# A change to a kernel

A Trainium2 kernel in Tile. Each change is traced through the code before it is run; then its result is given, and at the end why.

## The inputs

From the reference program:

~~~python
D_MODEL = 1024
BATCH = 1
SEQ = 256
DEPTH = 1
HEAD_DIM = 64
NSA_HEADS = 8
NSA_KV_GROUPS = 2
NSA_REP = NSA_HEADS // NSA_KV_GROUPS
CMP_BLOCK = 32
CMP_STRIDE = 16
CMP_HIDDEN = 128
SLC_BLOCK = 64
SLC_TOP = 16
NSA_WINDOW = 512
NSA_QBLOCK = 64
FORCE_SCORE = 1.0e4
DIL_CONFIGS = ((128, 1), (512, 4), (2048, 16))
DIL_GROUPS = 3
DIL_HEADS_PER_GROUP = 4
DIL_HEADS = DIL_GROUPS * DIL_HEADS_PER_GROUP
DIL_QBLOCK = 128
D_FF = 2816
CONV_WIDTH = 3
RMS_EPS = 1e-6
NEG_INF = -1e30
D_IN = (NSA_HEADS * HEAD_DIM + 6 * NSA_KV_GROUPS * HEAD_DIM + 3 * NSA_HEADS
        + 3 * DIL_HEADS * HEAD_DIM + 2 * D_MODEL)
kernel_name = "hybrid_nsa_dilated_gated_merge"
_drawn_inputs = setup_inputs
def setup_inputs(seed: int = 0) -> dict:
    key = jax.random.key(seed)
    ks = jax.random.split(key, 20)
    f = jnp.float32
    dh = HEAD_DIM
    def nrm(k, shape, scale):
        return jax.random.normal(k, shape, f) * scale
    return {
        "x": jax.random.normal(ks[0], (BATCH, SEQ, D_MODEL), f),
        "g_mix": 1.0 + nrm(ks[1], (DEPTH, D_MODEL), 0.01),
        "w_in": nrm(ks[2], (DEPTH, D_MODEL, D_IN), D_MODEL ** -0.5),
        "pe_cmp_k": nrm(ks[3], (DEPTH, CMP_BLOCK, dh), 0.1),
        "w_cmp_k1": nrm(ks[4], (DEPTH, CMP_BLOCK * dh, CMP_HIDDEN), (CMP_BLOCK * dh) ** -0.5),
        "w_cmp_k2": nrm(ks[5], (DEPTH, CMP_HIDDEN, dh), CMP_HIDDEN ** -0.5),
        "pe_cmp_v": nrm(ks[6], (DEPTH, CMP_BLOCK, dh), 0.1),
        "w_cmp_v1": nrm(ks[7], (DEPTH, CMP_BLOCK * dh, CMP_HIDDEN), (CMP_BLOCK * dh) ** -0.5),
        "w_cmp_v2": nrm(ks[8], (DEPTH, CMP_HIDDEN, dh), CMP_HIDDEN ** -0.5),
        "w_proj_nsa": nrm(ks[9], (DEPTH, NSA_HEADS * dh, D_MODEL), (NSA_HEADS * dh) ** -0.5),
        "w_proj_dil": nrm(ks[10], (DEPTH, DIL_HEADS_PER_GROUP * dh, D_MODEL), (DIL_HEADS_PER_GROUP * dh) ** -0.5),
        "w_out": nrm(ks[11], (DEPTH, D_MODEL, D_MODEL), D_MODEL ** -0.5),
        "g_ffn": 1.0 + nrm(ks[12], (DEPTH, D_MODEL), 0.01),
        "w_up": nrm(ks[13], (DEPTH, D_MODEL, 2 * D_FF), D_MODEL ** -0.5),
        "conv_w": nrm(ks[14], (DEPTH, CONV_WIDTH, D_FF), CONV_WIDTH ** -0.5),
        "conv_b": nrm(ks[15], (DEPTH, D_FF), 0.01),
        "w_down": nrm(ks[16], (DEPTH, D_FF, D_MODEL), D_FF ** -0.5),
        "g_final": 1.0 + nrm(ks[17], (D_MODEL,), 0.01),
    }
def setup_inputs(seed=0):
    import zlib
    import numpy as np
    out = dict(_drawn_inputs(seed))
    spreads = {}
    factors = {'g_mix': 8.0,
     'pe_cmp_k': 8.0,
     'pe_cmp_v': 9.743,
     'g_ffn': 30.866,
     'conv_b': 41.613,
     'g_final': 33.064}
    for name, (base, spread) in spreads.items():
        noise = np.random.default_rng([zlib.crc32(name.encode()), seed]).standard_normal(out[name].shape)
        drawn = base * np.exp(spread * noise) if base else spread * noise
        out[name] = __import__('jax').numpy.asarray(drawn.astype(out[name].dtype))
    for name, factor in factors.items():
        out[name] = (out[name] * factor).astype(out[name].dtype)
    return out
~~~

## The kernel

This version passes the check below. Parts that the changes do not touch are left out, as marked.

~~~python
from contextlib import ExitStack
import numpy as np
import concourse.bass as bass
import concourse.bacc as bacc
import concourse.masks as masks
import concourse.tile as tile
from concourse import mybir
from concourse.bass_utils import run_bass_kernel_spmd
F32 = mybir.dt.float32
F32R = mybir.dt.float32r
I32 = mybir.dt.int32
AF = mybir.ActivationFunctionType
OP = mybir.AluOpType
PSUM = bass.MemoryType.PSUM
S = 256
D = 1024
DFF = 2816
NF = DFF // 256
DIN = 5656
LAG = 2
FIRST_ITEM = 9
CHUNKS = (1, 1, 1, 1, 2, 2)
HALF = 1120
SHARED = {25: 1024, 26: 1024}
EPS = 1e-6
BIG = 1e30
UW = 2240
SLOPE_A = [float(s) for s in (2.0 ** (-8.0 * np.arange(1, 9) / 8)).astype(np.float32)]
SLOPE_B = [float(s) for s in (2.0 ** (-8.0 * np.arange(1, 13) / 12)).astype(np.float32)]
DIL = [((0, 0), (2, 0)), ((1, 0), (0, 1)), ((2, 1), (1, 1)), ((0, 2), (2, 2)), ((1, 2), (0, 3)), ((2, 3), (1, 3))]
INS = ["x", "g_mix", "w_in", "pe_cmp_k", "w_cmp_k1", "w_cmp_k2", "pe_cmp_v", "w_cmp_v1", "w_cmp_v2",
       "w_proj_nsa", "w_proj_dil", "w_out", "g_ffn", "w_up", "conv_w", "conv_b", "w_down", "g_final"]
def blocks(w):
    def kc(m, *rng):
        m = m.reshape(m.shape[0] // 128, 128, m.shape[1]).transpose(1, 0, 2)
        return np.concatenate([m[:, :, c0:c1] for c0, c1 in rng], axis=2)
    wi, wu, wd = w["w_in"][0], w["w_up"][0], w["w_down"][0]
    b = [kc(wi, (512, 768), (768, 896), (1024, 1152)), kc(wi, (896, 1024), (1152, 1304)), None, None]
    for i in range(2):
        b[2 + i] = kc(wi, *[(h * 64, h * 64 + 64) for h in (2 * i, 2 * i + 4, 2 * i + 1, 2 * i + 5)])
    for c in (1304, 2072):
        cols = [(c + (4 * g + s) * 64, c + (4 * g + s) * 64 + 64) for pair in DIL for g, s in pair]
        b += [kc(wi, *cols[i:i + 4]) for i in (0, 4, 8)]
    b[6:6] = [kc(w["w_cmp_v1"][0], (0, 128))]
    b[5:5] = [kc(w["w_cmp_k1"][0], (0, 128))]
    b += [kc(wi, (c, c + 256)) for c in range(2840, DIN, 256)]
    pn = w["w_proj_nsa"][0].reshape(2, 4, 64, D).transpose(1, 0, 2, 3).reshape(512, D)
    b += [kc(pn, (0, 512)), kc(w["w_proj_dil"][0], (0, D)), kc(pn, (512, 1024))]
    b += [kc(w["w_out"][0], (c, c + 256)) for c in range(0, D, 256)]
    for j in range(NF + LAG):
        if j < NF:
            b += [kc(wu, (c, c + 256)) for c in (j * 256, DFF + j * 256)]
        if j >= LAG:
            b.append(kc(wd[(j - LAG) * 256:(j - LAG + 1) * 256], (0, D)))
    return [m.reshape(128, -1) for m in b]
def small(w):
    def t(v):
        return v.reshape(-1, 128).T
    return np.concatenate([t(w["g_mix"]), t(w["g_ffn"]), t(w["conv_b"]), t(w["conv_w"]), t(w["pe_cmp_k"]),
                           t(w["pe_cmp_v"]), w["w_cmp_k2"][0], w["w_cmp_k2"][0], w["w_cmp_v2"][0]], axis=1)
def first_units(w):
    x = w["x"][0].T.reshape(8, 128, S).transpose(1, 0, 2)
    f = np.concatenate([x, blocks(w)[0].reshape(128, 8, 512)], axis=2)
    g = w["g_mix"].reshape(-1, 128).T
    out = [np.concatenate([f[:, 0, :512], g], axis=1), f[:, 0, 512:]] + [f[:, k] for k in range(1, 8)]
    return np.concatenate([c.reshape(-1) for c in out])
class Unit:
    def __init__(self, n, mm, evac=None, split=None, pre=None, o=0):
        self.n, self.mm, self.evac, self.split, self.pre, self.o = n, mm, evac, split, pre, o
        self.raw = self.hi = self.lo = None
def build(ctx, tc, a, out):
    nc = tc.nc
    V, A, P, T = nc.vector, nc.scalar, nc.gpsimd, nc.tensor
    const = ctx.enter_context(tc.tile_pool(name="const", bufs=1))
    wraw = ctx.enter_context(tc.tile_pool(name="wraw", bufs=3))
    wsp = ctx.enter_context(tc.tile_pool(name="wsp", bufs=3))
    ps = ctx.enter_context(tc.tile_pool(name="ps", bufs=2, space=PSUM))
    ctx.enter_context(tc.manual_schedule())
    def pd(shape, tag="d"):
        return ps.tile([128] + shape, F32, name="ps_" + tag, tag=tag, bufs=1 if tag == "s" else 2)
    xT = const.tile([128, 8, S], F32, name="xT")
    sm_ = const.tile([128, 328], F32, name="small")
    ident = const.tile([128, 128], F32, name="ident")
    masks.make_identity(nc, ident)
    cst = const.tile([128, 4], F32, name="cst")
# ... lines 86 to 90 left out
    def split_tiles(u):
        u.hi = wsp.tile([128, UW], F32R, name="whi", tag="hi")
        u.lo = wsp.tile([128, UW], F32R, name="wlo", tag="lo")
    def split_hi(u, c0=0, c1=None):
        c1 = c1 or u.n
        A.activation(u.hi[:, u.o + c0:u.o + c1], u.raw[:, c0:c1], AF.Copy)
    def split_lo(u, c0=0, c1=None, eng=None):
        c1 = c1 or u.n
        (eng or V).tensor_sub(u.lo[:, u.o + c0:u.o + c1], u.raw[:, c0:c1], u.hi.bitcast(F32)[:, u.o + c0:u.o + c1])
    def split_range(u, c0, c1):
        split_hi(u, c0, c1)
        split_lo(u, c0, c1)
    def hi_of(i):
        if 2 <= i < len(units):
            split_tiles(units[i])
            (units[i].split or (split_hi, split_lo))[0](units[i])
    def lo_of(i):
        if 2 <= i < len(units):
            if i == 27:
                split_lo(units[i], 1024, 2048, P)
                return
            if i in SHARED:
                split_lo(units[i], 0, SHARED[i])
                split_lo(units[i], SHARED[i], 2048, P)
                return
            if i == NFIRST + 1:
                split_lo(units[i], 0, 1024)
                split_lo(units[i], 1024, 2048)
                return
            (units[i].split or (split_hi, split_lo))[1](units[i])
    def load_range(u, c0, c1, q=None):
        (q or nc.sync).dma_start(u.raw[:, c0:c1], bass.AP(tensor=a["wts"].tensor, offset=a["wts"].offset + u.off + c0,
                                                          ap=[[u.n, 128], [1, c1 - c0]]))
    def load_unit(u):
        u.raw = wraw.tile([128, UW], F32, name="raw", tag="raw")
        load_range(u, 0, u.n)
    def parts(groups, w_stationary=True, start=True, stop=True):
        banks = set()
        kick = rt.pop("kick", None)
        if kick:
            (wh, _, xh, _), po = groups[0][2][0], groups[0][1]
            l, r = (wh, xh) if w_stationary else (xh, wh)
            po = pd([64], kick) if len(kick) == 1 else po[:, :64]
            T.matmul(po, l, r[:, :64], start=True, stop=True, skip_group_check=True)
        for (bank, po, ks) in groups:
            for (wh, wl, xh, xl) in ks:
                for x in (xh, xl):
                    l, r = (wh, x) if w_stationary else (x, wh)
                    T.matmul(po, l, r, start=start and bank not in banks, stop=False, skip_group_check=True)
                    banks.add(bank)
        for (bank, po, ks) in groups:
            for n, (wh, wl, xh, xl) in enumerate(ks):
                l, r = (wl, xh) if w_stationary else (xh, wl)
                T.matmul(po, l, r, start=False, stop=stop and n == len(ks) - 1, skip_group_check=True)
    def w3(u, k):
        n = u.n // k
        return (u.hi[:, u.o:u.o + u.n].rearrange("p (k c) -> p k c", k=k),
                u.lo[:, u.o:u.o + u.n].rearrange("p (k c) -> p k c", k=k))
    hTh = const.tile([128, 8, S], F32R, name="hTh")
    hTl = const.tile([128, 8, S], F32R, name="hTl")
    tiny = const.tile([128, 16], F32, name="tiny")
    G2, CB, peT = sm_[:, 8:16], sm_[:, 16:38], sm_[:, 104:136]
    w2k, w2v = sm_[:, 136:264], sm_[:, 264:328]
    def CW(w, t):
        return sm_[:, 38 + 22 * w + t:39 + 22 * w + t]
    def split_x(kt, x, g):
        A.activation(hTh[:, kt], x, AF.Copy, scale=g[:, kt:kt + 1])
        V.scalar_tensor_tensor(hTl[:, kt], x, g[:, kt:kt + 1], hTh.bitcast(F32)[:, kt],
                               op0=OP.mult, op1=OP.subtract)
    def mean_sq(acc, tag):
        p = pd([2], tag)
        for t in range(2):
            T.matmul(p[:, t:t + 1], acc[:, t * 128:(t + 1) * 128], inv_d, start=True, stop=True)
        return p
    def rstd_of(p, name):
        rs = tiny[:, 4:6]
        A.activation(rs, p, AF.Identity, bias=epsc)
        P.tensor_tensor(out=rs, in0=rs, in1=nhalf, op=OP.pow)
        return rs
    def rows_of(rs, name, tag):
        p = pd([S], tag)
        for t in range(2):
            T.matmul(p[:, t * 128:(t + 1) * 128], rs[:, t:t + 1].to_broadcast([128, 128]), ident,
                     start=True, stop=True)
        R = const.tile([128, S], F32, name=name)
        A.activation(R, p, AF.Copy)
        return R
    def bc(R, n):
        return R[:, None, :].to_broadcast([128, n, R.shape[-1]])
    st = ExitStack()
    att = st.enter_context(tc.tile_pool(name="att", bufs=1))
    gates = att.tile([128, 2, 24], F32, name="gates")
    qa = att.tile([128, 4, S], F32, name="qa", tag="qa")
    oah = att.tile([128, 4, S], F32R, name="oah")
    oal = att.tile([128, 4, S], F32R, name="oal")
    KH = att.tile([128, 2, 2, S], F32R, name="KH")
    KL = att.tile([128, 2, 2, S], F32R, name="KL")
    xn = [att.tile([128, D], F32, name="xn", tag=t, bufs=n) for t, n in (("E", 2), ("PT", 3))]
    scB = att.tile([128, 16], F32, name="scB")
    first = [att.tile([128, n * 768 + 8 * (t == "QS")], F32, name="first", tag=t)
             for n, t in zip(CHUNKS, ("QS", "MA", "qb", "MB", "kb", "vb"))]
    M = {}
    def mixer_tiles():
        M["QS"] = att.tile([128, 8, S], F32R, name="QS", tag="QS")
        for n in ("qb", "kb"):
            M[n] = att.tile([128, 6, S], F32, name=n, tag=n)
        M["vb"] = att.tile([128, 2, 3, 256], F32, name="vb", tag="vb")
    Vn = att.tile([128, 2, 280], F32, name="Vn")
    OB = {}
    rt = {}
    def mmT(u, tiles, k, xh, xl, tag="d"):
        p = pd([len(tiles), S], tag)
        wh, wl = w3(u, k)
        parts([(0, p[:, i], [(wh[:, kt, c * 128:c * 128 + 128], wl[:, kt, c * 128:c * 128 + 128], xh[:, kt], xl[:, kt])
                             for kt in range(k)]) for i, c in enumerate(tiles)])
        return p
    def mm_plain(u, tag="d"):
        u.p = mmT(u, [0, 1], 8, hTh, hTl, tag)
    def mm_chunks(chunks, hooks=(), order=(0, 1, 2)):
        def f(u):
# ... lines 211 to 214 left out
            for n in chunks:
                for q, o in enumerate(order):
                    l, r = ((wh, hTh), (wl, hTh), (wh, hTl))[o]
                    for i in range(2):
                        for kt in range(k0, k0 + n):
                            T.matmul(u.p[:, i], l[:, kt, i * 128:i * 128 + 128], r[:, kt],
                                     start=kt == 0 and i == 0 and q == 0, stop=kt == 7 and q == 2,
                                     skip_group_check=True)
                k0 += n
                if k0 in hk:
                    hk[k0]()
        return f
    def mm_nat(u, n):
        wh, wl = w3(u, 8)
        if 2 * n <= 512:
            p = pd([2, n])
            u.p = [p[:, 0], p[:, 1]]
        else:
            p = pd([2, 512], "s")
            u.p = [p[:, 0, :n], p[:, 1, :n]]
        parts([(t if 2 * n > 512 else 0, u.p[t],
                [(wh[:, kt], wl[:, kt], hTh[:, kt, t * 128:t * 128 + 128], hTl[:, kt, t * 128:t * 128 + 128])
                 for kt in range(8)]) for t in range(2)], False)
    xr = {}
    def xc_tile():
        xr["XC"] = att.tile([128, 4, 8, 65], F32R, name="XC", tag="MB")
        V.memset(xr["XC"].bitcast(F32)[:, :, :, 64], 0.0)
    def ev_cmp(u):
        R = rt["R"]
        t = att.tile([128, 2, 2, 128], F32, name="E", tag="E", bufs=2)
        f = att.tile([128, 4, 256], F32, name="PT", tag="PT", bufs=3)
# ... lines 246 to 258 left out
    def split_cmp(i):
        f, XC = xr["f"][:, 2 * i:2 * i + 2].rearrange("p a (c m) -> p a m c", m=8), xr["XC"][:, 2 * i:2 * i + 2]
        A.activation(XC[:, :, :, 0:32], f, AF.Copy)
        V.tensor_sub(XC[:, :, :, 32:64], f, XC.bitcast(F32)[:, :, :, 0:32])
# ... lines 263 to 265 left out
        def part(v, qs, k0, n):
            u = units[v]
            wh, wl = w3(u, 8)
            for q in qs:
                l, r = ((wh, hTh), (wh, hTl), (wl, hTh))[q]
                for i in range(2):
                    for kt in range(k0, k0 + n):
                        T.matmul(u.p[:, i], l[:, kt, i * 128:i * 128 + 128], r[:, kt],
                                 start=kt == 0 and i == 0 and q == 0, stop=kt == 7 and q == 2,
                                 skip_group_check=True)
# ... lines 276 to 280 left out
    def ev_k(to, lo, n=2, scale=None):
        def f(u):
            dst = M[to] if isinstance(to, str) else to
            if scale is None:
                V.tensor_tensor(out=dst[:, lo:lo + n], in0=u.p, in1=bc(rt["R"], n), op=OP.mult)
            else:
                V.scalar_tensor_tensor(dst[:, lo:lo + n], u.p, scale, bc(rt["R"], n), op0=OP.mult, op1=OP.mult)
        return f
    def mm_third(u):
        p = pd([2, 512], "s")
        u.p = [p[:, 0, :280], p[:, 1, :280]]
        wh, wl = w3(u, 8)
        for half in range(2):
            parts([(t, u.p[t],
                    [(wh[:, kt], wl[:, kt], hTh[:, kt, t * 128:t * 128 + 128], hTl[:, kt, t * 128:t * 128 + 128])
                     for kt in range(4 * half, 4 * half + 4)]) for t in range(2)], False,
                  start=half == 0, stop=half == 1)
            if half == 0:
                rt["R"] = rows_of(rt["rs"], "R", "o")
    def ev_ka(u):
        k = att.tile([128, 2, S], F32, name="E", tag="E", bufs=2)
        V.tensor_tensor(out=k, in0=u.p, in1=bc(rt["R"], 2), op=OP.mult)
        xr["k"] = k
        for g in range(2):
            A.activation(KH[g * 64:g * 64 + 64, g], k[g * 64:g * 64 + 64], AF.Copy)
    def split_keys():
        k = xr["k"]
        for g in range(2):
            h = slice(g * 64, g * 64 + 64)
            A.activation(KH[64 - g * 64:128 - g * 64, g], k[h], AF.Copy)
            V.tensor_sub(KL[h, g], k[h], KH.bitcast(F32)[h, g])
    units.append(Unit(2048, lambda u: None, ev_ka))
    def w1_parts(u, i):
        dst = (u.hi, u.lo)[i]
        r = u.raw[:, i * 1024:i * 1024 + 1024].rearrange("p (m c) -> p m c", m=8)
        return [x[:, :2048].rearrange("p (m h c) -> p m h c", m=8, h=2) for x in (dst, dst.bitcast(F32))] + [r]
    def w1_hi(u):
        for i in range(2):
            d, _, r = w1_parts(u, i)
            A.activation(d[:, :, 0], r, AF.Copy)
    def w1_lo(u):
        for i in range(2):
            d, h, r = w1_parts(u, i)
            V.tensor_sub(d[:, :, 1], r, h[:, :, 0])
    def mm_w1(i):
        def f(u):
            if i == 0:
                rt["ph"] = pd([2, 2, 128])
            p = rt["ph"]
            for m in range(16):
                w = (u.hi, u.lo)[m // 8][:, :2048].rearrange("p (m c) -> p m c", m=8)
                x = xr["XC"][:, 2 * i + m // 8, m % 8, m // 8:m // 8 + 64]
                T.matmul(p[0:64, i].rearrange("p h c -> p (h c)"), x, w[:, m % 8], start=m == 0, stop=m == 15,
                         skip_group_check=True)
        return f
    def ev_v(u):
        for t in range(2):
            A.activation(Vn[:, t, :], u.p[t], AF.Copy, scale=rt["rs"][:, t:t + 1])
    def gates_of():
        A.activation(gates, Vn[:, :, 256:280], AF.Exp, scale=-1.0)
        V.tensor_scalar(gates, gates, 1.0, None, op0=OP.add)
        V.reciprocal(gates, gates)
    units.append(Unit(2240, mm_third, ev_v))
    def q_parts(i):
        for g in range(2):
            h = slice(g * 64, g * 64 + 64)
            o = slice(64 - g * 64, 128 - g * 64)
            for j in (2 * i, 2 * i + 1):
                q, f = g * 4 + j, 1.0 / SLOPE_A[g * 4 + j]
                A.activation(M["QS"][h, q], qa[h, j], AF.Copy, scale=f)
                V.scalar_tensor_tensor(M["QS"][o, q], qa[h, j], f, M["QS"].bitcast(F32)[h, q],
                                       op0=OP.mult, op1=OP.subtract)
    def ev_qb(lo):
        def f(u):
            for i in range(2):
                V.scalar_tensor_tensor(M["qb"][:, lo + i], u.p[:, i], scB[:, lo + i:lo + i + 1], rt["R"],
                                       op0=OP.mult, op1=OP.mult)
        return f
# ... lines 359 to 366 left out
    def ev_vb(i):
        def f(u):
            for t in range(2):
                A.activation(M["vb"][:, t, i, :], u.p[t], AF.Copy, scale=rt["rs"][:, t:t + 1])
        return f
    for i in range(3):
        units.append(Unit(2048, lambda u: mm_nat(u, 256), ev_vb(i), o=32))
    ML = {}
    def ev_ml(i):
        def f(u):
            ab = i // 4
            if i % 4 == 0:
                ML[ab] = att.tile([128, 8, S], F32, name="ML%d" % ab, tag="MA" if ab == 0 else "MB")
            ev_k(ML[ab], 2 * (i % 4))(u)
        return f
# ... lines 382 to 384 left out
    def mix_out(i, h, hook=None):
        if h == 0:
            mixh.append(att.tile([128, 4, S], F32R, name="mixh", tag="E", bufs=2))
            mixl.append(att.tile([128, 4, S], F32R, name="mixl", tag="PT", bufs=3))
        hs = slice(4 * i + 2 * h, 4 * i + 2 * h + 2)
        ho = slice(2 * h, 2 * h + 2)
        m = ML[0][:, hs]
        V.tensor_tensor(out=m, in0=m, in1=ML[1][:, hs], op=OP.add)
        A.activation(mixh[i][:, ho], m, AF.Copy)
        if hook:
            hook()
        V.tensor_sub(mixl[i][:, ho], m, mixh[i].bitcast(F32)[:, ho])
    def mm_pd(u):
        for h in range(4):
            p = mmT(u, [2 * h, 2 * h + 1], 2, OB['h'], OB['l'], "do"[h % 2])
            mB = ML[1][:, 2 * h:2 * h + 2]
            V.tensor_tensor(out=mB, in0=p, in1=mB, op=OP.mult)
            if h % 2:
                mix_out(0, h // 2)
    def mm_pn(i):
        def f(u):
            for h in range(2):
                p = mmT(u, [2 * h, 2 * h + 1], 4, oah, oal)
                m = ML[0][:, 4 * i + 2 * h:4 * i + 2 * h + 2]
                V.tensor_tensor(out=m, in0=p, in1=m, op=OP.mult)
                if i:
                    mix_out(1, h, None if h else between)
        return f
    def between():
        split_lo(units[27], 0, 1024)
        hi_of(28)
# ... lines 416 to 437 left out
    def ev_out(c):
        def f(u):
# ... lines 440 to 443 left out
            if c == 0:
                rt["sqs"] = att.tile([128, 4, 2, S], F32, name="sqs", tag="MA")
# ... lines 446 to 450 left out
            if c == 3:
                rt["acc2"] = const.tile([128, S], F32, name="acc2")
# ... lines 453 to 457 left out
    def ev_u(j):
        def f(u):
            f_ = ffn["pool"]
            U = f_.tile([128, 576], F32, name="U", tag="U", bufs=2)[:, :2 * S + 4].rearrange("p (c s) -> p c s", c=2)
            V.memset(U[:, :, 0:2], 0.0)
            V.tensor_tensor(out=U[:, :, 2:], in0=u.p, in1=bc(rt["R2"], 2), op=OP.mult)
            C = f_.tile([128, 2, S], F32, name="C", tag="C", bufs=2)
# ... lines 465 to 473 left out
    def pre_g(j):
        def f(u):
            C = ffn["C", j]
            A.activation(C, C, AF.Gelu_apprx_tanh)
            V.tensor_tensor(out=C, in0=C, in1=bc(rt["R2"], 2), op=OP.mult)
        return f
    def ev_g(j):
        def f(u):
            f_ = ffn["pool"]
            M = f_.tile([128, 2, S], F32, name="M", tag="M", bufs=2)
            V.tensor_tensor(out=M, in0=u.p, in1=ffn["C", j], op=OP.mult)
            ffn["M", j] = M
        return f
    def post_g(j):
        def f():
            f_ = ffn["pool"]
            M = ffn["M", j]
            h = f_.tile([128, 2, S], F32R, name="ah", tag="ah", bufs=4)
            l = f_.tile([128, 2, S], F32R, name="al", tag="al", bufs=4)
            A.activation(h, M, AF.Copy)
            V.tensor_sub(l, M, h.bitcast(F32))
            ffn["a", j] = (h, l)
        return f
# ... lines 497 to 500 left out
        start, seen = j == (0 if own is None else NF - 2), set()
# ... lines 502 to 510 left out
    def mm_down(j):
        def f(u):
            if j == 0:
                s2 = pd([2, 512], "s")
                ta = pd([512], "t")
                tb = pd([512], "t")
                ffn["y"] = [[s2[:, 0], s2[:, 1]], [ta, tb]]
            if j < NF - 2:
                mm_down_part(u, j, [(t, ch) for t in range(2) for ch in range(2)])
        return f
    def norm2():
        rt["rs2"] = rstd_of(mean_sq(rt["acc2"], "o"), "rs2")
    def mm_up(j, o):
        def f(u):
            if j == 0 and o == 0:
                mm_chunks((6, 2))(u)
            elif j == 0:
                mm_chunks((4, 4), [(4, norm2)], (0, 2, 1))(u)
            else:
                u.p = mmT(u, [0, 1], 8, hTh, hTl, "do"[j % 2])
        return f
    NFIRST = len(units)
# ... lines 533 to 544 left out
    base = att.tile([128, 256], F32, name="base")
    tab = att.tile([128, 5, 256], F32, name="tab")
    def causal(o, i):
        P.affine_select(out=o, in_=i, pattern=[[-1, 256]], compare_op=OP.is_ge, fill=BIG, base=128,
                        channel_multiplier=1)
    def tables_pool1():
        P.iota(base, pattern=[[-1, 256]], base=128, channel_multiplier=1, allow_small_or_imprecise_dtypes=True)
        causal(tab[:, 0], base)
        P.affine_select(out=tab[:, 2], in_=tab[:, 0], pattern=[[1, 256]], compare_op=OP.is_ge, fill=BIG,
                        base=0, channel_multiplier=-1)
    def tables_pool2():
        TC = att.tile([128, 2, 4, 2, 16], F32, name="TC")
        cb = att.tile([128, 2, 16], F32, name="cb")
        P.iota(cb, pattern=[[128, 2], [-16, 16]], base=-31, channel_multiplier=1, allow_small_or_imprecise_dtypes=True)
        bi = att.tile([128, 272], I32, name="bi")
# ... lines 560 to 569 left out
    def tables_dve():
        M01 = att.tile([128, 2, 16], F32, name="M01")
        V.tensor_scalar(M01, tabs["cb"], 0.0, None, op0=OP.is_ge)
        pi = att.tile([128, 512], I32, name="pi")
# ... lines 574 to 577 left out
        V.tensor_scalar(pen, pi, 0.0, BIG, op0=OP.is_gt, op1=OP.mult)
# ... lines 579 to 581 left out
        mg = att.tile([128, 2], F32, name="mg")
        pj = att.tile([128, 1], I32, name="pj")
# ... lines 584 to 587 left out
    def tables_pool3():
        causal(tab[:, 3], tab[:, 3])
        causal(tab[:, 4], tab[:, 1])
        causal(tab[:, 1], tab[:, 1])
    cmp_ = {}
    def cmp_sum():
        S2 = att.tile([128, 2, 128], F32, name="S2", tag="c1")
        P.memset(S2[64:128], 0.0)
        p, s = rt["ph"][0:64], S2[0:64]
        A.activation(s, p[:, :, 0], AF.Copy)
        V.tensor_tensor(out=s, in0=p[:, :, 1], in1=s, op=OP.add)
        cmp_["S2"] = S2
    def cmp_fold():
        cmp_["cm"] = pd([512], "o")
        p = cmp_["cm"][:, 0:64].rearrange("p (i c) -> p i c", i=2)
        for i in range(2):
            T.matmul(p[:, i], cmp_["S2"][:, i], tabs["E2"], start=True, stop=True)
    def cmp_gelu():
        w = att.tile([128, 3, 64], F32, name="gl")
        x, y, e = w[:, 0], w[:, 1], w[:, 2]
        A.activation(x, cmp_["cm"][:, 0:64], AF.Copy)
        V.scalar_tensor_tensor(y, x, 0.044715, x, op0=OP.mult, op1=OP.mult)
        V.scalar_tensor_tensor(y, y, 1.0, x, op0=OP.add, op1=OP.mult)
        V.tensor_scalar(y, y, -50.0, None, op0=OP.max)
        A.activation(e, y, AF.Exp, scale=-2.0 * float(np.sqrt(2.0 / np.pi)))
        V.tensor_scalar(e, e, 1.0, None, op0=OP.add)
        V.reciprocal(e, e)
        hk = att.tile([128, 32], F32, name="hk")
        hv = att.tile([128, 4, 32], F32, name="hv")
        V.tensor_tensor(out=hk, in0=x[:, 0:32], in1=e[:, 0:32], op=OP.mult)
        V.tensor_tensor(out=hv, in0=x[:, None, 32:64].to_broadcast([128, 4, 32]),
                        in1=e[:, None, 32:64].to_broadcast([128, 4, 32]), op=OP.mult)
        cmp_["hk"], cmp_["hv"] = hk, hv
    def cmp_kv():
        p = cmp_["cm"][:, 64:224]
        T.matmul(p[:, 0:32], w2k, cmp_["hk"], start=True, stop=True)
        T.matmul(p[:, 64:128], cmp_["hv"].rearrange("p r c -> p (r c)"), w2v, start=True, stop=True)
        cmp_["pkv"] = p
    def cmp_kv_ev():
        p = cmp_["pkv"]
        kc = cmp_["kc"]
        for g in range(2):
            V.tensor_copy(kc[g * 64:g * 64 + 64, g * 16:g * 16 + 16], p[g * 64:g * 64 + 64, g * 16:g * 16 + 16])
        vc = att.tile([128, 2, 64], F32, name="vc")
        for g in range(2):
            V.tensor_scalar(vc[:, g, :], p[:, 64:128], tabs["mg"][:, g:g + 1], None, op0=OP.mult)
        cmp_["vc"] = vc
    class Cmp:
        def by_keys(self):
            p = cmp_["cm"][:, 256:512]
            for j in range(4):
                T.matmul(p[32 * j:32 * j + 32], cmp_["kc"], qa[:, j], start=True, stop=True, skip_group_check=True)
            self.sT = att.tile([128, S], F32, name="pcT", tag="pcT")
            A.activation(self.sT, p, AF.Copy)
        def qk(self):
            p = cmp_["cm"][:, 256:512]
            for t in range(2):
                T.transpose(p[:, t * 128:t * 128 + 128], self.sT[:, t * 128:t * 128 + 128], ident)
            self.p = p.rearrange("p (t j c) -> p t j c", t=2, j=4)
        def sm(self):
            E = att.tile([128, 2, 8, 16], F32, name="Ec", tag="c1")
            st_ = att.tile([128, 3, 2, 8], F32, name="cst")
            mn, dn, f = st_[:, 0], st_[:, 1], st_[:, 2]
            V.tensor_tensor(out=E, in0=self.p.rearrange("p t j (g c) -> p t (j g) c", g=2),
                            in1=tabs["TC"].rearrange("p t j g c -> p t (j g) c"), op=OP.add)
            V.tensor_reduce(out=mn, in_=E, op=OP.min, axis=mybir.AxisListType.X)
            V.tensor_tensor(out=E, in0=E, in1=mn[:, :, :, None].to_broadcast([128, 2, 8, 16]), op=OP.subtract)
            A.activation(E, E, AF.Exp, scale=-1.0)
            self.E, self.dn, self.f = E, dn, f
# ... lines 657 to 669 left out
        def tr(self):
            p = pd([S], "o")
            for t in range(2):
                T.transpose(p[:, t * 128:(t + 1) * 128], self.E[:, t].rearrange("p h c -> p (h c)"), ident)
            self.pt = p
        def te(self):
            pT = att.tile([128, S], F32, name="pcT", tag="pcT")
            V.tensor_copy(pT, self.pt)
            cmp_["pT"] = pT
        def pv(self):
            pass
        def fin(self):
            pass
    oA, oB = {}, {}
    class Nsa:
        def __init__(self, js, t):
            self.js, self.t, self.nk = js, t, 128 * (t + 1)
            self.n = 4 * len(js)
        def qk(self):
            js, t, nk = self.js, self.t, self.nk
            self.s = pd([2, 512], "s")
            w = 2 * nk
            for c, j in enumerate(js):
                o = [self.s[:, g, c * w:c * w + w].rearrange("p (b k) -> p b k", b=2) for g in range(2)]
                q = [M["QS"][:, g * 4 + j, t * 128:(t + 1) * 128] for g in range(2)]
                for g in range(2):
                    T.matmul(o[g], q[g], KH[:, g, :, :nk], start=c == 0, stop=False, skip_group_check=True)
                for g in range(2):
                    T.matmul(o[g], q[g], KL[:, g, :, :nk], start=False, stop=True, skip_group_check=True)
        def sm(self):
            js, t, nk, n = self.js, self.t, self.nk, self.n
            E = att.tile([128, 1024], F32, name="E", tag="E", bufs=2)
            self.E = E[:, :n * nk].rearrange("p (a k) -> p a k", a=n)
            st_ = att.tile([128, 24], F32, name="ast", tag="ast", bufs=2)
            mn, dn = st_[:, 0:n], st_[:, 8:8 + n]
            for c, j in enumerate(js):
                for g in range(2):
                    for b in range(2):
                        i = 4 * c + 2 * g + b
                        V.tensor_tensor_reduce(out=self.E[:, i],
                                               in0=self.s[:, g, (2 * c + b) * nk:(2 * c + b + 1) * nk],
                                               in1=tab[:, 0, 256 - nk:256], scale=SLOPE_A[g * 4 + j], scalar=3e38,
                                               op0=OP.add, op1=OP.min, accum_out=mn[:, i:i + 1])
            for i in range(n):
                A.activation(self.E[:, i], self.E[:, i], AF.Exp, bias=mn[:, i:i + 1], scale=-1.0,
                             accum_out=dn[:, i:i + 1])
            self.st = st_
        def sm2(self):
            js, t, n = self.js, self.t, self.n
            dn, f = self.st[:, 8:8 + n], self.st[:, 16:16 + n]
            V.tensor_scalar(dn, dn, 1e-30, None, op0=OP.max)
            V.reciprocal(dn, dn)
            for c, j in enumerate(js):
                gt = gates[:, t].rearrange("p (g j b) -> p g j b", g=2, j=4)[:, :, j, 1:3]
                V.tensor_tensor(out=f[:, 4 * c:4 * c + 4].rearrange("p (g b) -> p g b", g=2),
                                in0=dn[:, 4 * c:4 * c + 4].rearrange("p (g b) -> p g b", g=2), in1=gt, op=OP.mult)
            for i in range(n):
                V.tensor_scalar(self.E[:, i], self.E[:, i], f[:, i:i + 1], None, op0=OP.mult)
        def tr(self):
            self.sl = [(c, k, b, g) for c in range(len(self.js)) for k in range(self.nk // 128)
                       for b in range(2) for g in range(2)]
            self.pt = []
            for q in range(2):
                p = pd([4, 128], "t")
                for i, (c, k, b, g) in enumerate(self.sl[4 * q:4 * q + 4]):
                    T.transpose(p[:, i], self.E[:, 4 * c + 2 * g + b, k * 128:(k + 1) * 128], ident)
                self.pt.append(p)
        def te(self):
            self.PT = att.tile([128, 8, 128], F32, name="PT", tag="PT", bufs=3)
            A.activation(self.PT[:, 0:4], self.pt[0], AF.Copy)
            A.activation(self.PT[:, 4:8], self.pt[1], AF.Copy)
        def pv(self):
            js, t = self.js, self.t
            if t == 1:
                oA[js[0]] = pd([S], "o")
            for i, (c, k, b, g) in enumerate(self.sl):
                T.matmul(oA[js[c]][g * 64:g * 64 + 64, t * 128:(t + 1) * 128],
                         Vn[:, k, b * 128 + g * 64:b * 128 + g * 64 + 64], self.PT[:, i],
                         start=t == 1 and i < 2, stop=False, skip_group_check=True)
            if t == 0:
                for j in js:
                    T.matmul(oA[j], cmp_["vc"][j * 32:j * 32 + 32].rearrange("p g d -> p (g d)"),
                             cmp_["pT"][j * 32:j * 32 + 32, :], start=False, stop=True, skip_group_check=True,
                             tile_position=(j * 32, 0))
        def fin(self):
            if self.t == 0:
                for j in self.js:
                    A.activation(oah[:, j], oA[j], AF.Copy)
                    V.tensor_sub(oal[:, j], oA[j], oah.bitcast(F32)[:, j])
    GRP = [(0, 1, 2), (2, 0, 1)]
    class Dil:
        def __init__(self, ss, t):
            self.ss, self.t, self.nk = ss, t, 128 * (t + 1)
        def qk(self):
            ss, t, nk = self.ss, self.t, self.nk
            pf = pd([2, 512], "s").rearrange("p b c -> p (b c)")
            self.ps = [pf[:, 256 * (s % 2):256 * (s % 2) + 768].rearrange("p (g k) -> p g k", g=3)
                       [:, :, 256 - nk if s % 2 else 0:256 if s % 2 else nk] for s in ss]
            todo = []
            for c, s in enumerate(ss):
                for q, g in enumerate(GRP[s % 2]):
                    i = [(g, s) in pair for pair in DIL].index(True)
                    todo.append((i, DIL[i].index((g, s)), c, q))
            if t == 0:
                todo.sort()
            else:
                todo = [todo[q] for q in ((1, 0, 2) if ss[0] % 2 else (0, 2, 1))]
            for i, up, c, q in todo:
                h = up * 64
                T.matmul(self.ps[c][:, q], M["qb"][h:h + 64, i, t * 128:(t + 1) * 128],
                         M["kb"][h:h + 64, i, :nk],
                         start=True, stop=True)
        def sm(self):
            ss, t, nk = self.ss, self.t, self.nk
            E = att.tile([128, 1024], F32, name="E", tag="E", bufs=2)
            self.E = E[:, :3 * len(ss) * nk].rearrange("p (c g k) -> p c g k", c=len(ss), g=3)
            st_ = att.tile([128, 24], F32, name="ast", tag="ast", bufs=2)
            self.dn = st_[:, 8:8 + len(ss)]
            for c, s in enumerate(ss):
                mn = st_[:, c:c + 1]
                V.tensor_tensor_reduce(out=self.E[:, c], in0=self.ps[c], in1=tab[:, 2 - s % 2:5 - s % 2, 256 - nk:256],
                                       scale=SLOPE_B[s], scalar=3e38, op0=OP.add, op1=OP.min, accum_out=mn)
                A.activation(self.E[:, c], self.E[:, c], AF.Exp, bias=mn, scale=-1.0, accum_out=self.dn[:, c:c + 1])
        def sm2(self):
            dn = self.dn
            V.tensor_scalar(dn, dn, 1e-30, None, op0=OP.max)
            V.reciprocal(dn, dn)
            for c in range(len(self.ss)):
                V.tensor_scalar(self.E[:, c], self.E[:, c], dn[:, c:c + 1], None, op0=OP.mult)
        def tr(self):
            self.sl = [(c, k, q) for k in range(self.nk // 128) for q in range(3) for c in range(len(self.ss))]
            self.pt = []
            for i in range(0, 6, 4):
                p = pd([4, 128], "t")
                for n, (c, k, q) in enumerate(self.sl[i:i + 4]):
                    T.transpose(p[:, n], self.E[:, c, q, k * 128:(k + 1) * 128], ident)
                self.pt.append(p)
        def te(self):
            self.PT = att.tile([128, 8, 128], F32, name="PT", tag="PT", bufs=3)
            A.activation(self.PT[:, 0:4], self.pt[0], AF.Copy)
            V.tensor_copy(self.PT[:, 4:6], self.pt[1][:, :2])
        def pv(self):
            ss, t = self.ss, self.t
            mine = {s: [(self.PT[:, i], k, GRP[s % 2][q]) for i, (c, k, q) in enumerate(self.sl) if ss[c] == s]
                    for s in ss}
            if t == 1:
                if ss[0] % 2 == 0:
                    oB["held"] = mine
                    return
                mine = {**oB["held"], **mine}
                oB[ss[0] // 2] = pd([S], "o")
            o = oB[ss[0] // 2]
            n = 3 * (t + 1)
            for i in range(n):
                for s, sl in mine.items():
                    pt, k, g = sl[i]
                    h = slice((s % 2) * 64, (s % 2) * 64 + 64)
                    T.matmul(o[h, t * 128:(t + 1) * 128], M["vb"][:, k, g, s * 64:s * 64 + 64], pt,
                             start=i == 0, stop=i == n - 1, skip_group_check=True)
        def fin(self):
            if self.t == 0:
                j = self.ss[0] // 2
                A.activation(OB['h'][:, j], oB[j], AF.Copy)
                V.tensor_sub(OB['l'][:, j], oB[j], OB['h'].bitcast(F32)[:, j])
    LA = 5
    loaded = 3
    u0, u1 = units[0], units[1]
    def load_to(n):
        nonlocal loaded
        while loaded < min(n, len(units)):
            load_unit(units[loaded])
            loaded += 1
# ... lines 842 to 844 left out
    def load_first(t, c0, n, q=nc.sync):
        nonlocal off
        q.dma_start(t[:, c0:c0 + n], bass.AP(tensor=a["first"].tensor, offset=a["first"].offset + off,
                                             ap=[[n, 128], [1, n]]))
        off += 128 * n
    load_first(first[0], 0, 520)
    load_first(first[0], 520, 256, nc.scalar)
    for n, f in zip(CHUNKS[1:], first[1:]):
        for k in range(n):
            load_first(f, 768 * k, 768)
    u2 = units[2]
    u2.raw = wraw.tile([128, UW], F32, name="raw", tag="raw")
# ... lines 857 to 864 left out
    for n in (512, 256, 128):
        T.matmul(pw[:, :n], epsc.to_broadcast([128, 128]), epsc.to_broadcast([128, n]), start=True, stop=True)
    kc0 = att.tile([128, 32], F32, name="kc0")
    V.memset(kc0, 0.0)
    cmp_["kc"] = kc0
    for g in range(2):
        P.memset(KL.bitcast(F32)[64 - g * 64:128 - g * 64, g], 0.0)
    for i, pair in enumerate(DIL):
        for up, (g, s) in enumerate(pair):
            P.memset(scB[up * 64:up * 64 + 64, i:i + 1], -0.125 / SLOPE_B[s])
    E2 = att.tile([128, 32], F32, name="E2")
    P.memset(E2[64:128], 0.0)
    V.tensor_tensor(out=E2[0:64], in0=ident[0:64, 0:32], in1=ident[0:64, 32:64], op=OP.add)
    tabs["E2"] = E2
    tables_pool1()
    tables_pool2()
    k = 0
    for n, f in zip(CHUNKS, first):
        for c in range(0, 768 * n, 768):
            x, r = f[:, c:c + 256], [f[:, c + 256:c + 512], f[:, c + 512:c + 768]]
# ... lines 885 to 888 left out
            if k < 2:
                V.tensor_copy(h[0], r[0])
            split_x(k, x, first[0][:, 512:520])
            for v in range(2):
                if k > 1 or v:
                    A.activation(h[v], r[v], AF.Copy)
                V.tensor_sub(l[v], r[v], h32[v])
            k += 1
    split_range(u2, 0, HALF)
    ms = tiny[:, 0:2]
    for t in range(2):
        A.activation(xn[t], xn[t], AF.Square, scale=1.0 / 32, accum_out=ms[:, t:t + 1])
    rt["rs"] = tiny[:, 2:4]
    A.activation(ms, ms, AF.Identity, bias=epsc)
    P.tensor_tensor(out=rt["rs"], in0=ms, in1=nhalf, op=OP.pow)
    tables_dve()
    split_range(u2, HALF, 2 * HALF)
    tables_pool3()
    items = {}
    seq = [c(h, t) for c in (Nsa, Dil) for q in (0, 2) for h, t in (((q,), 1), ((q + 1,), 1), ((q, q + 1), 0))]
    for n, it in enumerate(seq):
        items.setdefault(FIRST_ITEM + n, []).append(it)
    items[11].append(Cmp())
    batches = {FIRST_ITEM + n + 5: seq[n:n + 3] for n in range(0, len(seq), 3)}
    def at(i):
        return items.get(i, [])
    post = []
    for i, u in enumerate(units):
        load_to(i + LA)
        if i == 9:
            cmp_sum()
        for it in batches.get(i - 1, []):
            it.fin()
        for it in at(i - 3):
            it.te()
        if i == 11:
            cmp_kv_ev()
        for it in at(i - 1):
            it.sm()
        if i > 2:
            lo_of(i + 1)
        if i == 10:
            cmp_gelu()
        for it in at(i - 1):
            it.sm2()
        if i == 14:
            nc.sync.dma_start(xT, a["xT"])
        if i == 3:
            hi_of(5)
            mixer_tiles()
            xc_tile()
            split_cmp(0)
            split_cmp(1)
            u1.evac(u1)
        if i == 4:
            split_keys()
        if i == 14:
            ob = att.tile([128, 4, S], F32R, name="ob", tag="qa")
# ... lines 947 to 950 left out
        if i == NFIRST:
            st.close()
            ffn["pool"] = ctx.enter_context(tc.tile_pool(name="ffn", bufs=1))
            gf = ffn["pool"].tile([128, D], F32, name="gf")
            nc.scalar.dma_start(gf, bass.AP(tensor=a["g_final"].tensor, offset=a["g_final"].offset,
                                            ap=[[0, 128], [1, D]]))
            X = ffn["pool"].tile([128, 2, D], F32, name="X")
            sq = ffn["pool"].tile([128, 512], F32, name="sq")
            Y = ffn["pool"].tile([128, 2, D], F32, name="Y")
# ... lines 960 to 964 left out
        if i == 2:
            split_tiles(units[3])
            for c in (0, 1024):
                split_hi(units[3], c, c + 1024)
        if not 24 <= i <= 26 and i > 1 and i != 3:
            hi_of(i + 2)
        if i == 2:
            u0.evac(u0)
            lo_of(3)
        if i == NFIRST + 1:
# ... lines 975 to 981 left out
                                ident)
            for q in range(4):
                A.activation(X[:, q // 2, q % 2 * 512:q % 2 * 512 + 512], pt[q], AF.Copy)
        if post:
            post.pop()()
        if u.pre:
            u.pre(u)
        if u.evac and i not in (0, 1, NFIRST):
            u.evac(u)
        if i in (6, 7):
            q_parts(i - 6)
        if i == 7:
            gates_of()
        if u.pre:
            post.append(post_g(len([q for q in units[:i] if q.pre])))
        first = [it for it in at(i) if isinstance(it, Nsa)]
        for it in first:
            it.qk()
        if i == 11:
            at(i)[-1].by_keys()
        for it in at(i - 2):
            it.tr()
        for it in at(i):
            if it not in first:
                it.qk()
        for it in batches.get(i, []):
            it.pv()
        if i == 9:
            cmp_fold()
        if i == 10:
            cmp_kv()
    ss3, rs3 = tiny[:, 6:11], tiny[:, 11:13]
    def last(t, ch, c0=0, c1=512):
# ... lines 1015 to 1018 left out
        for j in (NF - 2, NF - 1):
            mm_down_part(downs[j], j, [(t, ch)], c0, c1, y if c0 else None)
        n = {(0, 0): 0, (1, 0): 1, (0, 1): 2, (1, 1): 3}[t, ch] + (c0 > 0)
        ss, r = ss3[:, n:n + 1], rs3[:, t:t + 1]
        V.tensor_tensor(out=xs, in0=xs, in1=y, op=OP.add)
        if c0:
            V.tensor_tensor_reduce(out=sq[:, w:2 * w], in0=xs, in1=xs, scale=1.0 / D, scalar=r,
                                   op0=OP.mult, op1=OP.add, accum_out=ss)
        else:
            A.activation(sq[:, :w], xs, AF.Square, scale=1.0 / 32, accum_out=ss)
            P.tensor_tensor(out=r, in0=r if ch else epsc, in1=ss, op=OP.add)
        if ch and (c0 or t == 0):
            P.tensor_tensor(out=r, in0=ss if c0 else r, in1=nhalf[:, 0:1], op=OP.pow)
        V.tensor_tensor(out=Y[:, t, ch * 512 + c0:ch * 512 + c1], in0=xs, in1=gf[:, ch * 512 + c0:ch * 512 + c1],
                        op=OP.mult)
    def store(t, c):
        o, r = out[0, t * 128:(t + 1) * 128], rs3[:, t:t + 1]
        if c < D:
            V.tensor_scalar(Y[:, t, c:], Y[:, t, c:], r, None, op0=OP.mult)
            nc.sync.dma_start(o[:, c:], Y[:, t, c:])
        A.activation(Y[:, t, :c], Y[:, t, :c], AF.Copy, scale=r)
        (nc.scalar if t else nc.sync).dma_start(o[:, :c], Y[:, t, :c])
    x = X[:, 1, 768:1024]
    V.tensor_tensor(out=x, in0=x, in1=ffn["y"][1][1][:, 256:512], op=OP.add)
    last(0, 0)
    last(1, 0)
# ... lines 1045 to 1049 left out
def kernel(**inputs):
# ... lines 1051 to 1053 left out
    laid = {"xT": np.ascontiguousarray(w["x"][0].T.reshape(8, 128, S).transpose(1, 0, 2)),
            "xn": np.ascontiguousarray(w["x"][0].reshape(2, 128, D).transpose(1, 0, 2)),
            "small": np.ascontiguousarray(small(w)),
            "first": first_units(w),
            "wts": np.concatenate([b.reshape(-1) for b in blocks(w)[1:]]),
            "g_final": np.ascontiguousarray(w["g_final"])}
    for name, v in laid.items():
        arrays[f"in_{name}_dram"] = v
        aps[name] = nc.dram_tensor(f"in_{name}_dram", v.shape, mybir.dt.from_np(v.dtype), kind="ExternalInput").ap()
    out = nc.dram_tensor("out_0_dram", (1, S, D), F32, kind="ExternalOutput").ap()
# ... lines 1064 to 1068 left out
~~~

## The check

Each version is built for the chip and then run in the instruction-level simulator with its race detector on. The run must end, and the outputs must be finite and agree with the reference within bounds. A version can fail by a data race, a semaphore race, a deadlock, NaN or inf, wrong values, a read of memory that it has not written, or a refusal by the build. The simulator fills memory that was never written with NaN and refuses most reads of bytes that still belong to an earlier tile. Tile gives a tile its slot at its first write; tiles of one tag take their slots in the order in which the code first writes them, while other ready work may be reordered; a deadlock over slots is found when the kernel is built.

## Change 1, to the kernel above

~~~diff
--- before.py
+++ after.py
@@ -27,7 +27,7 @@
 UW = 2240
 SLOPE_A = [float(s) for s in (2.0 ** (-8.0 * np.arange(1, 9) / 8)).astype(np.float32)]
 SLOPE_B = [float(s) for s in (2.0 ** (-8.0 * np.arange(1, 13) / 12)).astype(np.float32)]
-DIL = [((0, 0), (2, 0)), ((1, 0), (0, 1)), ((2, 1), (1, 1)), ((0, 2), (2, 2)), ((1, 2), (0, 3)), ((2, 3), (1, 3))]
+DIL = [((g, s), (g, s + 1)) for s in (0, 2) for g in range(3)]
 INS = ["x", "g_mix", "w_in", "pe_cmp_k", "w_cmp_k1", "w_cmp_k2", "pe_cmp_v", "w_cmp_v1", "w_cmp_v2",
        "w_proj_nsa", "w_proj_dil", "w_out", "g_ffn", "w_up", "conv_w", "conv_b", "w_down", "g_final"]
 def blocks(w):
@@ -183,8 +183,8 @@
     qa = att.tile([128, 4, S], F32, name="qa", tag="qa")
     oah = att.tile([128, 4, S], F32R, name="oah")
     oal = att.tile([128, 4, S], F32R, name="oal")
-    KH = att.tile([128, 2, 2, S], F32R, name="KH")
-    KL = att.tile([128, 2, 2, S], F32R, name="KL")
+    KH = att.tile([128, 2, 2, S], F32R, name="KH", tag="KH")
+    KL = att.tile([128, 2, 2, S], F32R, name="KL", tag="KL")
     xn = [att.tile([128, D], F32, name="xn", tag=t, bufs=n) for t, n in (("E", 2), ("PT", 3))]
     scB = att.tile([128, 16], F32, name="scB")
     first = [att.tile([128, n * 768 + 8 * (t == "QS")], F32, name="first", tag=t)
@@ -757,9 +757,29 @@
                     A.activation(oah[:, j], oA[j], AF.Copy)
                     V.tensor_sub(oal[:, j], oA[j], oah.bitcast(F32)[:, j])
     GRP = [(0, 1, 2), (2, 0, 1)]
+    dk = {}
+    def dil_tiles():
+        d = att.tile([128, 8 * S], F32R, name="DK", tag="QS")
+        dk["kh"] = [d[:, c:c + 3 * S].rearrange("p (i k) -> p i k", i=3) for c in (48, 48 + 3 * S)]
+        dk["q"] = d[:, 1600:1984].rearrange("p (i k) -> p i k", i=3)
+        dk["kl"] = [att.tile([128, 4, S], F32R, name="D" + t, tag=t)[:, :3] for t in ("KH", "KL")]
+        for up, kl in enumerate(dk["kl"]):
+            P.memset(kl.bitcast(F32)[64 - up * 64:128 - up * 64], 0.0)
     class Dil:
         def __init__(self, ss, t):
             self.ss, self.t, self.nk = ss, t, 128 * (t + 1)
+        def split(self):
+            if self.t == 0:
+                return
+            up, i = self.ss[0] % 2, 3 * (self.ss[0] // 2)
+            h, o = slice(up * 64, up * 64 + 64), slice(64 - up * 64, 128 - up * 64)
+            self.q, self.kh, self.kl = dk["q"], dk["kh"][up], dk["kl"][up]
+            q, k = M["qb"][h, i:i + 3, 128:256], M["kb"][h, i:i + 3]
+            A.activation(self.q[h], q, AF.Copy)
+            A.activation(self.kh[h], k, AF.Copy)
+            A.activation(self.kh[o], k, AF.Copy)
+            V.tensor_sub(self.q[o], q, self.q.bitcast(F32)[h])
+            V.tensor_sub(self.kl[h], k, self.kh.bitcast(F32)[h])
         def qk(self):
             ss, t, nk = self.ss, self.t, self.nk
             pf = pd([2, 512], "s").rearrange("p b c -> p (b c)")
@@ -770,11 +790,17 @@
                 for q, g in enumerate(GRP[s % 2]):
                     i = [(g, s) in pair for pair in DIL].index(True)
                     todo.append((i, DIL[i].index((g, s)), c, q))
-            if t == 0:
-                todo.sort()
-            else:
-                todo = [todo[q] for q in ((1, 0, 2) if ss[0] % 2 else (0, 2, 1))]
-            for i, up, c, q in todo:
+            if t == 1:
+                seen = set()
+                for k in (self.kh, self.kl):
+                    for i, up, c, q in sorted(todo):
+                        o = self.ps[c][:, q]
+                        bank = (ss[0] % 2 + q) // 2
+                        T.matmul(o, self.q[:, i % 3], k[:, i % 3], start=bank not in seen, stop=k is self.kl,
+                                 skip_group_check=True)
+                        seen.add(bank)
+                return
+            for i, up, c, q in sorted(todo):
                 h = up * 64
                 T.matmul(self.ps[c][:, q], M["qb"][h:h + 64, i, t * 128:(t + 1) * 128],
                          M["kb"][h:h + 64, i, :nk],
@@ -905,11 +931,12 @@
     split_range(u2, HALF, 2 * HALF)
     tables_pool3()
     items = {}
-    seq = [c(h, t) for c in (Nsa, Dil) for q in (0, 2) for h, t in (((q,), 1), ((q + 1,), 1), ((q, q + 1), 0))]
+    seq = [Nsa(h, t) for q in (0, 2) for h, t in (((q,), 1), ((q + 1,), 1), ((q, q + 1), 0))]
+    seq += [Dil(h, t) for q in (0, 2) for h, t in (((q, q + 1), 0), ((q,), 1), ((q + 1,), 1))]
     for n, it in enumerate(seq):
         items.setdefault(FIRST_ITEM + n, []).append(it)
     items[11].append(Cmp())
-    batches = {FIRST_ITEM + n + 5: seq[n:n + 3] for n in range(0, len(seq), 3)}
+    batches = {FIRST_ITEM + n + 5: sorted(seq[n:n + 3], key=lambda it: -it.t) for n in range(0, len(seq), 3)}
     def at(i):
         return items.get(i, [])
     post = []
@@ -925,6 +952,11 @@
             cmp_kv_ev()
         for it in at(i - 1):
             it.sm()
+        if i == FIRST_ITEM + 6:
+            dil_tiles()
+        for it in at(i):
+            if isinstance(it, Dil):
+                it.split()
         if i > 2:
             lo_of(i + 1)
         if i == 10:
@@ -994,7 +1026,7 @@
             gates_of()
         if u.pre:
             post.append(post_g(len([q for q in units[:i] if q.pre])))
-        first = [it for it in at(i) if isinstance(it, Nsa)]
+        first = [it for it in at(i) if isinstance(it, Nsa) or isinstance(it, Dil) and it.t]
         for it in first:
             it.qk()
         if i == 11:
~~~

### Trace

1. Hunks in order.
- `DIL`: pair i becomes ((g,s),(g,s+1)); changes host column order, `scB`, and the lookup in `Dil.qk`.
- `KH`, `KL` get explicit tags "KH", "KL" (att, bufs=1, 2048 B per partition).
- `dil_tiles`: DK [128,2048] F32R on tag "QS"; DKH, DKL [128,4,256] on tags "KH", "KL"; Pool memsets.
- `Dil.split`: hi/lo copies of q and k for t=1.
- `Dil.qk` for t=1: K=128 f32r matmuls into PSUM tag "s". For t=0: `sorted(todo)` on the new `DIL`.
- `seq`: Dil order is now t=0 pair, then the two t=1 items; batches are sorted t=1 first.
- Main loop: `dil_tiles()` at i=15, `split()` at each Dil item; t=1 qk issued before `tr`.

2. Does the new `DIL` keep host and device consistent? Pairs: i=0..2 are (g,0),(g,1); i=3..5 are (g,2),(g,3). `blocks` takes `cols` pair by pair, so qb/kb tile i holds head (g,s) on partitions 0-63 and (g,s+1) on 64-127. `scB[up*64:..., i] = -0.125 / SLOPE_B[s]` is built from the same list. In `split`, `up = ss[0] % 2`, `i = 3 * (ss[0] // 2)`, so local index g is pair i+g, and `i % 3` in `qk` equals g. `M["vb"]` comes from columns 2840 on, independent of `DIL`. The unit list using `ev_qb` is left out. The printed mapping is consistent.

3. Timeline. Nsa items sit at i=9..14. Dil((0,1),0) is at 15, Dil((0,),1) at 16, Dil((1,),1) at 17, Dil((2,3),0) at 18, and the t=1 items at 19 and 20. Batches run pv at 14, 17, 20, 23. The last Dil item is still at 20, so `fin` stays at 21 and 24.

4. Can the slots be taken at i=15? The last readers of `M["QS"]`, `KH` and `KL` are the matmuls of Nsa((2,3),0).qk at i=14, issued before `dil_tiles()`. Tag QS: first[0] 776×4=3104 B, QS 8192 B, DK 8192 B, no growth. Tags KH/KL: old 2×2×256×4 = 4096 B, correcting step 1's 2048 B; new 4×256×4 = 4096 B. Each predecessor's release depends only on earlier instructions, so no slot cycle forms.

5. Who writes the bytes of DK before they are read? kh[0] is columns 48..816, kh[1] 816..1584, q 1600..1984: disjoint and below 2048.
- Item 16 (up=0): q[0:64] hi by ACT, q[64:128] lo by DVE; kh[0] both halves by ACT; kl[0][0:64] by DVE; kl[0][64:128] zeroed by the memset (up=0 gives 64:128).
- Item 17 (up=1): q[64:128] hi, q[0:64] lo; kh[1] both halves; kl[1][64:128]; the memset zeroed kl[1][0:64].
- Items 19, 20 rewrite the same views after the qk of 16 and 17; Tile tracks that WAR.
The `tensor_sub` inputs `q` and `self.q[h]` both start at partition up*64, as do `k` and `kh[h]`. Every byte read has a writer.

6. Arithmetic of t=1. q·kh over 128 partitions gives qhi·khi + qlo·khi; q·kl gives qhi·klo + qlo·0. All three terms are present.

7. Start flags of t=1. s even: `ps` starts at column 0, q=0,1,2 at 0, 256, 512; banks 0,0,1 = `q // 2`. s odd: columns 256, 512, 768; banks 0,1,1 = `(1 + q) // 2`. For s=1, `GRP[1]=(2,0,1)`, sorted order is q=1 (bank 1, start), q=2 (bank 1, bits clear, overwrite), q=0 (bank 0, start). The kl pass then accumulates with no start. One start per bank comes first, the idiom the Trainium skill's "PSUM — Partial Sum Buffer" describes. All these matmuls use the full 128 rows. This part closes.

8. pv and batches. Sorted order is s even t=1 (held), s odd t=1 (allocates `oB`, writes columns 128:256), then t=0 (columns 0:128), as before. PT tag with bufs=3: te at 18, 19, 20 are live until pv at 20; te at 21 follows. Nsa((2,3),0) te at 17 is released by pv at 17. No slot shortage.

9. t=0 qk, item 15, nk=128, no PE dependency between the matmuls. Columns: s=0 puts q=0,1,2 at 0, 256, 512 (128 wide). s=1 starts at 256 and slices 128:256, so q=0,1,2 sit at 384, 640, 896. Bank 0 is columns 0-511, bank 1 is 512-1023. Each matmul has K=64 with operands at `h = up * 64`, so up selects the row tile. All write 128 partitions.

New order from `sorted(todo)`, as (i, up, q, column, bank):
- (0, 0, q0, 0, bank 0)
- (0, 1, q1, 640, bank 1)
- (1, 0, q1, 256, bank 0)
- (1, 1, q2, 896, bank 1)
- (2, 0, q2, 512, bank 1)
- (2, 1, q0, 384, bank 0)

Bank 0 receives rows up=0, 0, 1; bank 1 receives up=1, 1, 0. The fourth and fifth matmuls are neighbours, on different row tiles, in the same bank 1 and all four quadrants.

10. Was the old layout free of this? With the old `DIL` for ss=(0,1): (0,0) up0 column 0; (2,0) up1 column 512; (1,0) up0 column 256; (0,1) up1 column 640; (2,1) up0 column 384; (1,1) up1 column 896. Every up=0 head lands in bank 0 and every up=1 head in bank 1. The irregular old list tied each row tile to its own bank; the new list removes that property.

11. Does anything order the fourth and fifth matmul? They write disjoint columns of one tile `pf`, read only qb/kb, and sit on one queue with no instruction between them. The Trainium skill's "TensorE: Matmul & The Clock Gate" states that matmuls start and end in program order but that those on different row groups run concurrently, a few ns apart. "PSUM — Partial Sum Buffer" states that different row tiles must not access one bank at the same time and that such writes raise a collision or give wrong sums. Queue order therefore does not separate them, and no printed line adds a wait: 128 columns at 896 from rows 64-127 overlap in time with 128 columns at 512 from rows 0-63 in bank 1. The third and sixth matmuls form a similar pair on bank 0, further apart. Item 18 (ss=(2,3), i=3..5) repeats the same pattern.

12. Weighing. Slots, first writes, t=1 flags and pv ordering close. The fault found is the unordered pair of TensorE writes from different row tiles into bank 1 of the "s" tile in the t=0 `Dil.qk` at i=15. It follows from the issue order itself, so it holds on every schedule, and it comes before any t=1 code runs. The forecast is a failure by PSUM bank conflict.

Verdict before the run: it fails with a data race (chance of passing: 22 in 100).

### Result

The version failed with a data race.

~~~text
PsumBankConflict: PSUM bank conflict (core 0): PE WRITE(ps_s_1462) and the earlier PE WRITE(ps_s_1462) both use PSUM bank 5, partitions 0-31, and nothing orders them: the earlier instruction is PE instruction #823 and engine PE is only synchronized with PE instructions through #763. PSUM collision: two Tensor Engine matmuls from different row tiles (stationary operands at SBUF partitions 64 and 0, tiling mode 64x128) write the same PSUM bank quadrant (partitions 0-127 and 0-127) without ordering. The PE array runs different row tiles of one tiling mode concurrently; on trn2 this is NRT error 1004 (PSUM_COLLISION) at 4 or more fp32 columns per matmul and silently wrong sums at 1-2 columns.
Prior Instruction I-1466 :  PE Matmult out=[dt.float32@ps_s_1462_set+896:[[1024, 128], [1, 128]]] in=[dt.float32@kb_442_set+98560:[[1536, 64], [1, 128]], dt.float32@qb_441_set+98560:[[1536, 64], [1, 128]]] start_tensor_calc=True stop_tensor_calc=True tile_size=(64, 128) tile_position=(64, 0) 
Current Instruction I-1467 :  PE Matmult out=[dt.float32@ps_s_1462_set+512:[[1024, 128], [1, 128]]] in=[dt.float32@kb_442_set+512:[[1536, 64], [1, 128]], dt.float32@qb_441_set+512:[[1536, 64], [1, 128]]] start_tensor_calc=True stop_tensor_calc=True tile_size=(64, 128) tile_position=(0, 0) 
~~~

## Trying a fix

Steps 9 to 11 found this. I-1466 at column 896 (step 9's fourth matmul, operands at partition 64) and I-1467 at column 512 (its fifth, partition 0) share PSUM bank 5. A repair can give each row tile its own bank: `up` now equals `s % 2`, so the layout by s can do it.

~~~diff
--- before.py
+++ after.py
@@ -784,6 +784,6 @@
             ss, t, nk = self.ss, self.t, self.nk
             pf = pd([2, 512], "s").rearrange("p b c -> p (b c)")
-            self.ps = [pf[:, 256 * (s % 2):256 * (s % 2) + 768].rearrange("p (g k) -> p g k", g=3)
-                       [:, :, 256 - nk if s % 2 else 0:256 if s % 2 else nk] for s in ss]
+            b = 256 * (2 - t)
+            self.ps = [pf[:, b * (s % 2):b * (s % 2) + 3 * nk].rearrange("p (g k) -> p g k", g=3) for s in ss]
             todo = []
             for c, s in enumerate(ss):
~~~

At t=0 even s now takes columns 0 to 383 in the first bank and odd s columns 512 to 895 in the second, so each row tile keeps one bank in items 15 and 18. At t=1 the offsets and the 768-column width are unchanged, so its bank flags still hold. `sm` gets the same shapes and `GRP` order. The remaining risk is the t=1 path, which comes after the reported stop: its rounding or a hazard on the reused slots. Chance of passing: 87 in 100.

The patched version passed the check.

The run confirms that the t=0 layout closes the fault and that the rest of change 1, with its t=1 path, passes in the simulator; the patched version was not run on a chip. The patch cures the fault without adding any order: only output columns move, so row tiles in different banks may still overlap. It gives up no part of the change. No other printed K=64 matmul needs this mend.

## Why change 1 failed

The rule comes from the Trainium skill's "PSUM — Partial Sum Buffer": two TensorE writes from different row tiles of one tiling mode must not be in one bank and quadrant at once, and queue order does not separate them.

Before the change the irregular `DIL` protected these lines: with the same `self.ps` lines, every up=0 head fell in the first bank of the tile and every up=1 head in the second. The skill page records error 1004 on trn2 at 4 or more fp32 columns, and these matmuls write 128, so a run on a chip would meet the fault too.

The trace in hindsight. Steps 9 to 11 decided it: the list of columns and row tiles named the pair that the message reports. Step 1 gave 2048 B per partition for `KH` and `KL`; they are 2×2×256×4 = 4096 B, as step 4 corrected. The bank-0 pair of step 11 (columns 256 and 384) is not in the message; whether it would also be flagged was not run, and the patched version has no such pair. Step 2 rested on the left-out unit list that uses `ev_qb`; the patched version, which keeps the new `DIL`, bears that mapping out in the simulator.

To carry over. When a change alters the row tiles, the output columns or the issue order of matmuls that use only part of the 128 rows, such as these K=64 ones, list each matmul's row tile, output partitions and PSUM bank in issue order. Then check that no quadrant of a bank receives unordered writes from two row tiles of one tiling mode.
